# A change to a kernel

A Trainium2 kernel in Tile for eight cores. Each change is traced through the code before it is run; then its result is given, and at the end why.

## The inputs

From the reference program:

~~~python
D_MODEL = 1024
BATCH = 1
SEQ = 1024
DEPTH = 1
CTX_LEN = 256
GRID_W = 64
EPS = 1e-6
ATT_HEADS = 8
ATT_KV_HEADS = 2
ATT_GROUP = ATT_HEADS // ATT_KV_HEADS
ATT_HEAD_DIM = 64
WINDOW = 128
ATT_BLOCK = 128
ROPE_BASE = 10000.0
ROPE_AXIS_DIM = ATT_HEAD_DIM // 2
ML_HEADS = 4
ML_V_DIM = 128
ML_QK_DIM = 64
ML_CHUNK = 64
ML_CONV = 3
ATT_WIDTH = ATT_HEADS * ATT_HEAD_DIM
ATT_KV_WIDTH = ATT_KV_HEADS * ATT_HEAD_DIM
ML_WIDTH = ML_HEADS * ML_V_DIM
ML_QK_WIDTH = ML_HEADS * ML_QK_DIM
ML_GATES = 4 * ML_HEADS
MIX_WIDTH = ATT_WIDTH + ML_WIDTH
FFN_HIDDEN = -(-8 * D_MODEL // (3 * 256)) * 256
COLS = (ATT_WIDTH, ATT_KV_WIDTH, ATT_KV_WIDTH, ML_QK_WIDTH, ML_QK_WIDTH, ML_WIDTH, ML_WIDTH, ML_GATES)
IN_WIDTH = sum(COLS)
SPLIT_AT = tuple(sum(COLS[:i + 1]) for i in range(len(COLS) - 1))
kernel_name = 'hymba_style_mlstm_swa_sandwich_adaln_block'
_drawn_inputs = setup_float32
def setup_float32(seed: int = 0) -> dict:
    key = jax.random.key(0)
    ks = jax.random.split(key, 20)
    nrm = lambda k, shape, s: jax.random.normal(k, shape, jnp.float32) * s
    fgt = jnp.linspace(3.0, 6.0, ML_HEADS, dtype=jnp.float32)
    zh = jnp.zeros((ML_HEADS,), jnp.float32)
    gate_base = jnp.concatenate([zh, fgt, zh, fgt])
    return {
        'x': nrm(ks[0], (BATCH, SEQ, D_MODEL), 1.0),
        'c': nrm(ks[1], (BATCH, D_MODEL), 1.0),
        'ctx': nrm(ks[2], (BATCH, CTX_LEN, D_MODEL), 1.0),
        'c_ctx': nrm(ks[3], (D_MODEL,), 1.0),
        'w_ada': nrm(ks[4], (DEPTH, D_MODEL, 6 * D_MODEL), 0.5 * D_MODEL ** -0.5),
        'b_ada': nrm(ks[5], (DEPTH, 6 * D_MODEL), 0.02),
        'g_pre_mix': 1.0 + nrm(ks[6], (DEPTH, D_MODEL), 0.05),
        'w_in': nrm(ks[7], (DEPTH, D_MODEL, IN_WIDTH), D_MODEL ** -0.5),
        'w_conv_qk': nrm(ks[8], (DEPTH, ML_CONV, 2 * ML_QK_WIDTH), ML_CONV ** -0.5),
        'b_gates': gate_base[None, :] + nrm(ks[9], (DEPTH, ML_GATES), 0.1),
        'attn_sink': nrm(ks[10], (DEPTH, ATT_HEADS), 0.5),
        'g_mlstm_out': 1.0 + nrm(ks[11], (DEPTH, ML_WIDTH), 0.05),
        'w_out': nrm(ks[12], (DEPTH, MIX_WIDTH, D_MODEL), MIX_WIDTH ** -0.5),
        'g_post_mix': 1.0 + nrm(ks[13], (DEPTH, D_MODEL), 0.05),
        'g_pre_ffn': 1.0 + nrm(ks[14], (DEPTH, D_MODEL), 0.05),
        'w_ffn_in': nrm(ks[15], (DEPTH, D_MODEL, 2 * FFN_HIDDEN), D_MODEL ** -0.5),
        'w_ffn_out': nrm(ks[16], (DEPTH, FFN_HIDDEN, D_MODEL), FFN_HIDDEN ** -0.5),
        'g_post_ffn': 1.0 + nrm(ks[17], (DEPTH, D_MODEL), 0.05),
    }
def setup_float32(seed=0):
    import zlib
    import numpy as np
    out = dict(_drawn_inputs(seed))
    spreads = {}
    factors = {'g_pre_mix': 2.849,
     'attn_sink': 64.0,
     'g_mlstm_out': 4.108,
     'g_post_mix': 3.656,
     'g_pre_ffn': 2.853,
     'g_post_ffn': 3.802}
    for name, (base, spread) in spreads.items():
        noise = np.random.default_rng([zlib.crc32(name.encode()), seed]).standard_normal(out[name].shape)
        drawn = base * np.exp(spread * noise) if base else spread * noise
        out[name] = __import__('jax').numpy.asarray(drawn.astype(out[name].dtype))
    for name, factor in factors.items():
        out[name] = (out[name] * factor).astype(out[name].dtype)
    return out
def setup_inputs():
    return {k: jnp.asarray(v).astype(jnp.bfloat16) for k, v in setup_float32(0).items()}
~~~

## The kernel

This version passes the check below. Parts that the changes do not touch are left out, as marked.

~~~python
import math
import numpy as np
import concourse.bass as bass
from concourse import mybir
F32 = mybir.dt.float32
BF = mybir.dt.bfloat16
AF = mybir.ActivationFunctionType
ALU = mybir.AluOpType
AX = mybir.AxisListType
ALL8 = [list(range(8))]
EPS = 1e-6
NEG = -1.0e30
# ... lines 13 to 101 left out
def kernel(tc, ins, outs):
# ... lines 103 to 106 left out
    V, A, G, T, SY = nc.vector, nc.scalar, nc.gpsimd, nc.tensor, nc.sync
# ... lines 108 to 111 left out
    def dump(name, ap):
        if DUMP is not None:
            DUMP(nc, tc, name, ap)
# ... lines 115 to 119 left out
    with es:
        cp = es.enter_context(tc.tile_pool(name="const", bufs=1))
# ... lines 122 to 125 left out
        pool_now = [ep_cm.__enter__()]
        pp = es.enter_context(tc.tile_pool(name="psum", bufs=6, space=bass.MemoryType.PSUM))
        pl = es.enter_context(tc.tile_pool(name="psuml", bufs=2, space=bass.MemoryType.PSUM))
        es.enter_context(tc.manual_schedule())
        def ps(shape, dt=F32):
            return pp.tile(shape, dt, name="pb", tag="pb")
        def psl(shape, dt=F32):
            return pl.tile(shape, dt, name="pl", tag="pl")
# ... lines 134 to 137 left out
        def TE(shape, dt, name, **kw):
            return pool_now[0].tile(shape, dt, name=name, **kw)
        cv = T1([128, 2], BF, "cv")
        A.dma_start(out=cv[:, 0:1], in_=ins["c"][0, :].rearrange("(p o) -> p o", o=1))
        A.dma_start(out=cv[:, 1:2], in_=ins["c_ctx"][:].rearrange("(p o) -> p o", o=1))
        A.preload_act_table_set("natural_log_exp_and_others")
        wada1 = wslot([128, 2048])
# ... lines 145 to 152 stand in the diff
        SEL2 = cb[0:17, 128:130]
        SELG = cb[0:17, 130:258]
        SELB = cb[0:16, 258:358]
# ... lines 156 to 158 left out
        DLT = cb[:, 742:758]
        SELW = cb[:, 758:1270]
        edg = cp.tile([128, 4], F32, name="edg")
        rows = T1([28, 128], BF, "rows")
        wgt = T1([128, 8, 16], BF, "wgt")
        A.dma_start(out=rows[0:8, :], in_=ins["g_pre_mix"][0, :].rearrange("(k p) -> k p", p=128))
        A.dma_start(out=rows[8:16, :], in_=ins["g_pre_ffn"][0, :].rearrange("(k p) -> k p", p=128))
        A.dma_start(out=rows[16:28, :], in_=ins["w_conv_qk"][0, :, :].rearrange("t (j p) -> (t j) p", p=128))
        mall1 = TE([17, 2048], BF, "mall1")
        G.dma_start(out=mall1[16:17, :], in_=ins["b_ada"][:, 0:2048])
        bgc = T1([16, 1], BF, "bgc")
        G.dma_start(out=bgc[:], in_=ins["b_gates"][0, :].rearrange("(p o) -> p o", o=1))
        G.dma_start(out=wgt[:], in_=w_in[0, :, 2304:2320].rearrange("(k p) n -> p k n", p=128))
        silp = T1([128, 32], BF, "silp")
        G.memset(silp[:], 0.0)
        mhalf = cp.tile([128, 1], F32, name="mhalf")
        G.memset(mhalf[:], -0.5)
# ... lines 176 to 180 left out
        SY.dma_start(out=xm[:], in_=x[0, bass.ds(psy * 128, 128), :])
        SY.dma_start(out=xe[0:1, :], in_=x[0, bass.ds((psy * 128 + 1023) % 1024, 1), :])
        SY.dma_start(out=xe[1:2, :], in_=x[0, bass.ds((psy * 128 + 128) % 1024, 1), :])
        SY.dma_start(out=xc[0][:], in_=ctx[0, 0:128, :])
        SY.dma_start(out=edg[:], in_=etab[bass.ds(psy, 1), :, :].rearrange("o p f -> (o p) f"))
        last_x = SY.dma_start(out=xc[1][:], in_=ctx[0, 128:256, :])
        se = T1([128, 2], F32, "se")
        A.activation(out=se[:], in_=cv[:], func=AF.Exp, scale=-1.0)
        V.tensor_scalar(out=se[:], in0=se[:], scalar1=1.0, scalar2=None, op0=ALU.add)
        V.reciprocal(out=se[:], in_=se[:])
        V.tensor_tensor(out=silp[:, 0:2], in0=cv[:], in1=se[:], op=ALU.mult)
        modp1 = TE([128, 512], BF, "modp1")
        pa = ps([128, 512])
# ... lines 194 to 199 stand in the diff
            for q in range(4):
                inc += cc.remote_dma_broadcast_einops(mall1[0:16, 512 * q:512 * q + 512], modp1[32 * q:32 * q + 2, :], remote_sem=s0, repeat="R p f -> S (R p) f")
            cc.wait_inc(s0, inc, acquire=[mall1[0:16, :]])
# ... lines 203 to 219 left out
        def warm(n):
            t = ps([128, 512])
# ... lines 222 to 228 left out
        def sq(src, n, eng, dst=None):
            junk = TE([128, 1024], BF, "junk", tag="junk", bufs=2)
# ... lines 231 to 249 left out
        V.tensor_copy(out=rT[:], in_=pT[:])
# ... lines 251 to 253 left out
        V.tensor_copy(out=bgf[:, 0:1], in_=pbg[:])
# ... lines 255 to 269 left out
        pm = ps([128, 16, 2])
# ... lines 271 to 284 left out
        G.tensor_scalar(out=mqp[:, 0, :], in0=MF, scalar1=edg[:, 0:1], scalar2=None, op0=ALU.min)
        G.tensor_scalar(out=mqp[:, 1, :], in0=MB, scalar1=edg[:, 1:2], scalar2=None, op0=ALU.min)
        G.tensor_scalar(out=mqp[:, 2, :], in0=MB, scalar1=edg[:, 0:1], scalar2=None, op0=ALU.min)
        G.tensor_scalar(out=mqp[:, 3, :], in0=MF, scalar1=edg[:, 1:2], scalar2=None, op0=ALU.min)
        pc = cp.tile([36, 240], F32, name="pc")
# ... lines 290 to 296 left out
        rope = cp.tile([128, 2, 128], BF, name="rope")
# ... lines 298 to 300 left out
        wada2 = wslot([128, 4096])
        for h in range(2):
            big(wada2[:, 2048 * h:2048 * h + 2048], ins["w_ada"][0, :, 2048 + 2048 * h:4096 + 2048 * h])
        mall2 = T1([17, 4096], BF, "mall2")
        gp17 = T1([17, 2, 1024], BF, "gp17")
        sink = cp.tile([128, 8], BF, name="sink")
        gml = cp.tile([128, 512], BF, name="gml")
        SY.dma_start(out=sink[:], in_=ins["attn_sink"][0, :].partition_broadcast(128))
        SY.dma_start(out=gml[:], in_=ins["g_mlstm_out"][0, :].partition_broadcast(128))
        SY.dma_start(out=mall2[16:17, :], in_=ins["b_ada"][:, 2048:6144])
        SY.dma_start(out=gp17[:, 0, :], in_=ins["g_post_mix"][0, :].partition_broadcast(17))
        SY.dma_start(out=gp17[:, 1, :], in_=ins["g_post_ffn"][0, :].partition_broadcast(17))
        msh = T1([128, 3, 8], F32, "msh")
        msc = T1([128, 3, 8], F32, "msc")
        V.tensor_copy(out=msh[:, 0:2, :], in_=pm[:, 0:8, :].rearrange("p k w -> p w k"))
        V.scalar_tensor_tensor(out=msc[:, 0:2, :], in0=pm[:, 8:16, :].rearrange("p k w -> p w k"), scalar=1.0, in1=rT[:, 0:8].unsqueeze(1).to_broadcast([128, 2, 8]), op0=ALU.add, op1=ALU.mult)
# ... lines 317 to 319 left out
        hef = T1([128, 8, 2], F32, "hef")
        for k in range(4):
            V.tensor_scalar(out=hxm[:, k, :], in0=pxm[0][:, k, :], scalar1=msc[:, 0, k:k + 1], scalar2=msh[:, 0, k:k + 1], op0=ALU.mult, op1=ALU.add)
# ... lines 323 to 328 stand in the diff
            V.tensor_scalar(out=hcm[:, k, 128:256], in0=pxc[1][:, k, :], scalar1=msc[:, 1, k:k + 1], scalar2=msh[:, 1, k:k + 1], op0=ALU.mult, op1=ALU.add)
        pqk = {2: ps([128, 2, 130]), 0: ps([128, 2, 130])}
        for s in (2, 0):
# ... lines 332 to 334 left out
        pg = psl([100, 384])
# ... lines 336 to 343 left out
        ep_cm.__exit__(None, None, None)
        mid_cm = tc.tile_pool(name="mid", bufs=1)
        pool_now[0] = mid_cm.__enter__()
        rst = TE([36, 384], F32, "rst")
        cm = TE([36, 128], F32, "cm")
        scall = TE([36, 8, 2], F32, "scall")
# ... lines 350 to 352 left out
        st = TE([64, 9, 130], BF, "st")
        vat = TE([128, 5, 2, 65], BF, "vat")
        dgw = TE([128, 16, 112], BF, "dgw")
        on64 = cp.tile([128, 128], BF, name="on64")
        nmr = TE([128, 4, 128], BF, "nmr")
# ... lines 358 to 376 left out
        V.tensor_copy(out=qk[:, 2:4, :], in_=pqk[2][:])
        A.copy(out=qk[:, 0:2, :], in_=pqk[0][:])
        A.activation(out=az[:], in_=pg[64:100, :], func=AF.Abs, bias=bgf[64:100, 0:1])
        A.activation(out=az[:], in_=az[:], func=AF.Exp, scale=-1.0)
        A.activation(out=az[:], in_=az[:], func=AF.Ln, bias=1.0)
        A.preload_act_table_set("exp_and_others")
        V.tensor_scalar(out=mz[:], in0=pg[64:100, :], scalar1=bgf[64:100, 0:1], scalar2=0.0, op0=ALU.add, op1=ALU.min)
        pcv = {}
        for s in (2, 0):
            pcv[s] = ps([128, 2, 128])
# ... lines 387 to 389 left out
        pv = ps([128, 512])
        for k in range(8):
            T.matmul(pv[:], lhsT=hxm[:, k, :], rhs=wG2[1][:, k, :], start=(k == 0), stop=(k == 7))
        V.tensor_tensor(out=lfn[:], in0=az[:], in1=mz[:], op=ALU.subtract)
        bbn = TE([36, 384], F32, "bbn")
        V.tensor_tensor_scan(out=bbn[:], data0=rst[:], data1=lfn[:], initial=0.0, op0=ALU.mult, op1=ALU.add)
        ths = {}
        for s in (2, 0):
            ths[s] = rt.tile([128, 2, 128], F32, name="th", bufs=2)
            A.activation(out=ths[s][:], in_=pcv[s][:], func=AF.Tanh, scale=0.5)
        A.copy(out=va[:, :, 0:128], in_=pv[:].rearrange("p (h d) -> p h d", h=4))
        kr = TE([128, 128], BF, "kr")
# ... lines 402 to 407 stand in the diff
        A.copy(out=kr[:], in_=pkk[:, 0:128])
        pva = ps([128, 3, 128])
        for k in range(8):
            T.matmul(pva[:, 0, :], lhsT=hxm[:, k, :], rhs=wmix[:, k, 128:256], start=(k == 0), stop=(k == 7))
        A.copy(out=kvt[:, 128:256], in_=pva[:, 0, :])
        tot = TE([36, 2], F32, "tot")
        V.tensor_copy(out=tot[:], in_=bbn[:, 127:384:256])
        bw = slice(32, 36)
        for s, c in ((slice(0, 128), 0), (slice(128, 384), 1)):
            V.scalar_tensor_tensor(out=bbn[bw, s], in0=lfn[bw, s], scalar=tot[bw, c:c + 1], in1=bbn[bw, s], op0=ALU.add, op1=ALU.subtract)
        u = TE([36, 384], F32, "u")
        V.scalar_tensor_tensor(out=u[:], in0=pg[0:36, :], scalar=bgf[0:36, 0:1], in1=bbn[:], op0=ALU.add, op1=ALU.add)
        pkr = ps([128, 128])
# ... lines 421 to 427 left out
        V.tensor_reduce(out=mx2[:, 0:1], in_=u[:, 0:128], axis=AX.X, op=ALU.max)
        V.tensor_reduce(out=mx2[:, 1:2], in_=u[:, 128:384], axis=AX.X, op=ALU.max)
        k1 = TE([128, 128], BF, "k1")
        k2 = TE([128, 128], BF, "k2")
        V.tensor_tensor(out=k1[:], in0=kr[:], in1=rope[:, 0, :], op=ALU.mult)
        V.tensor_scalar(out=mx2[:, 1:2], in0=mx2[:, 1:2], scalar1=0.0, scalar2=None, op0=ALU.max)
        V.tensor_tensor(out=k2[:], in0=pkr[:], in1=rope[:, 1, :], op=ALU.mult)
        nb = TE([36, 2], F32, "nb")
        V.tensor_scalar(out=nb[:], in0=mx2[:], scalar1=-1.0, scalar2=LN32, op0=ALU.mult, op1=ALU.add)
        V.tensor_tensor(out=kvt[:, 0:128], in0=k1[:], in1=k2[:], op=ALU.add)
# ... lines 438 to 457 stand in the diff
        V.tensor_tensor(out=mct[:], in0=mx2[:, 1:2], in1=tot[:, 1:2], op=ALU.subtract)
        pTB = ps([64, 4], BF)
        T.transpose(pTB[:, 0:3], rowsB[:], I_b[0:3, 0:3])
        wcB = TE([64, 3], F32, "wcB")
        V.tensor_copy(out=wcB[:], in_=pTB[:, 0:3])
        cdgB = TE([64, 3, 64], BF, "cdgB")
        V.tensor_tensor(out=cdgB[:], in0=I_b[0:64, 0:64].unsqueeze(1).to_broadcast([64, 3, 64]), in1=wcB[:].unsqueeze(2).to_broadcast([64, 3, 64]), op=ALU.mult)
        V.scalar_tensor_tensor(out=qT[:], in0=ths[0][:], scalar=1.0, in1=pcv[0][:], op0=ALU.add, op1=ALU.mult)
        hB = pte % 4
        pkc = ps([64, 256])
        for k in range(8):
            T.matmul(pkc[:], lhsT=wG2[0][:, k, bass.ds(hB * 64 + 256, 64)], rhs=hcm[:, k, :], start=(k == 0), stop=(k == 7))
        A.copy(out=kpad[:, 1:257], in_=pkc[:])
        A.copy(out=ka[:, 0:256], in_=pkk[:, 128:384])
        pkt = ps([128, 2, 128], BF)
        for j in range(2):
            T.transpose(pkt[:, j, :], kT[:, j, :], I_b)
        ptk = psl([128, 18])
        oh8 = pc[0:36, 232:240]
        noh8 = pc[0:36, 224:232]
# ... lines 478 to 482 left out
        V.tensor_copy(out=wtk[:], in_=ptk[:, 0:10])
# ... lines 484 to 487 left out
        V.tensor_scalar(out=utok[:], in0=ptk[:, 10:18], scalar1=LN32, scalar2=None, op0=ALU.add)
# ... lines 489 to 492 left out
        A.activation(out=thc[:], in_=pcb[:], func=AF.Tanh, scale=0.5)
        A.copy(out=vat[:, 0:3, :, 0:64], in_=pva[:].rearrange("p c (g d) -> p c g d", g=2))
# ... lines 495 to 498 left out
        A.copy(out=vc[:, :, 0:128], in_=pvc[:])
        kcb = TE([64, 256], BF, "kcb")
        V.scalar_tensor_tensor(out=kcb[:], in0=thc[:], scalar=1.0, in1=pcb[:], op0=ALU.add, op1=ALU.mult)
        qa = TE([128, 4, 128], BF, "qa")
# ... lines 503 to 507 left out
        A.activation(out=qa[:], in_=pqa[:], func=AF.Copy, scale=0.125)
        psts = []
        for b in range(3):
            hds = range(3 * b, min(3 * b + 3, 8))
            pst = ps([64, 3, 129])
# ... lines 513 to 515 left out
        pct = ps([128, 2, 64], BF)
        for c in range(2):
            T.transpose(pct[:, c, :], kcb[:, 128 * c:128 * c + 128], I_b[0:64, 0:64])
        kwc = TE([128, 2, 64], BF, "kwc")
        V.tensor_tensor(out=kwc[:], in0=pct[:], in1=wtk[:, 8:10].unsqueeze(2).to_broadcast([128, 2, 64]), op=ALU.mult)
        V.tensor_copy(out=st[:, 0:3, 0:129], in_=psts[0][:])
        A.copy(out=st[:, 3:6, 0:129], in_=psts[1][:])
        psc = ps([64, 129])
        for c in range(2):
            T.matmul(psc[:], lhsT=kwc[:, c, :], rhs=vc[:, c, :], start=(c == 0), stop=(c == 1))
# ... lines 526 to 537 stand in the diff
            t = wslot([128, 8, 2, 256])
            for u_ in range(2):
                big(t[:, :, u_, :], kp(ins["w_ffn_in"][0, :, 2816 * u_ + 256 * i:2816 * u_ + 256 * i + 256]))
# ... lines 541 to 546 left out
                big(t[:, 2 * h:2 * h + 2, :], kp(ins["w_ffn_out"][0, 512 * i + 256 * h:512 * i + 256 * h + 256, :]))
            wfo.append(t)
        pqr = ps([128, 4, 128])
# ... lines 550 to 570 stand in the diff
        esk = TE([128, 2, 4], F32, "esk")
        hv = [slice(0, 64), slice(64, 128)]
        sl, sx = {}, {}
        sinkv = sink[:].rearrange("p (g j) -> p g j", g=2)
        def kblk(c):
            return kvt[:, 0:128] if c == 0 else ka[:, 128 * c - 128:128 * c]
        def q_scores(b):
            for j in (2 * b, 2 * b + 1):
                for g in range(2):
                    sl[g, j] = ps([128, 384])
                    T.matmul(sl[g, j][:, 128:256], lhsT=I_b, rhs=mqp[:, 0, :], start=True, stop=False)
                    T.matmul(sl[g, j][:, 256:384], lhsT=I_b, rhs=mqp[:, 1, :], start=False, stop=False)
                for g in range(2):
                    T.matmul(sl[g, j][:, 0:128], lhsT=qr[hv[g], j, :], rhs=kvt[hv[g], 0:128], start=False, stop=False)
                for g in range(2):
                    T.matmul(sl[g, j][:, 128:384], lhsT=qr[hv[g], j, :], rhs=ka[hv[g], 256:512], start=False, stop=True)
            for g in range(2):
                sx[g, b] = ps([128, 2, 256])
            for j in (2 * b, 2 * b + 1):
                for g in range(2):
                    T.matmul(sx[g, b][:, j % 2, :], lhsT=qr[hv[g], j, :], rhs=ka[hv[g], 0:256], start=True, stop=True)
        def q_max(b):
            for j in (2 * b, 2 * b + 1):
                for g in range(2):
                    V.tensor_reduce(out=mx[:, 0, g, j:j + 1], in_=sl[g, j][:], axis=AX.X, op=ALU.max)
                    yield
            for g in range(2):
                V.tensor_reduce(out=mx[:, 1, g, 2 * b:2 * b + 2], in_=sx[g, b][:], axis=AX.X, op=ALU.max)
                yield
        def q_neg(b):
            bs = slice(2 * b, 2 * b + 2)
            V.tensor_tensor(out=m1[:, :, bs], in0=mx[:, 0, :, bs], in1=mx[:, 1, :, bs], op=ALU.max)
            yield
            V.tensor_tensor(out=m1[:, :, bs], in0=m1[:, :, bs], in1=sinkv[:, :, bs], op=ALU.max)
            yield
            V.tensor_scalar(out=nm[:, :, bs], in0=m1[:, :, bs], scalar1=-1.0, scalar2=None, op0=ALU.mult)
# ... lines 607 to 620 stand in the diff
                pts[g, b] = TE([128, 5, 2, 128], BF, f"pt{g}{b}")
        def k_probs(b):
            bs = slice(2 * b, 2 * b + 2)
            for cs in ((0, 1), (3, 4), (2,)):
                t = {}
                for g in range(2):
                    t[g] = ps([128, len(cs), 2, 128])
                    if cs[0] == 3:
                        for i, c in enumerate(cs):
                            T.matmul(t[g][:, i], lhsT=I_b, rhs=mqp[:, c - 1, :].unsqueeze(1).to_broadcast([128, 2, 128]), start=(i == 0), stop=False)
                for i, c in enumerate(cs):
                    for g in range(2):
                        T.matmul(t[g][:, i], lhsT=kblk(c)[hv[g]], rhs=qr[hv[g], bs, :], start=(cs[0] != 3 and i == 0), stop=False)
                    for g in range(2):
                        T.matmul(t[g][:, i], lhsT=on64[hv[g], :], rhs=nmr[hv[g], bs, :], start=False, stop=(i == len(cs) - 1))
                for g in range(2):
                    A.activation(out=pts[g, b][:, cs[0]:cs[0] + len(cs)], in_=t[g][:], func=AF.Exp)
        att = TE([128, 512], BF, "att")
        attv = att[:].rearrange("p (g j d) -> p g j d", g=2, j=4)
        def p_values(b):
            po = psl([128, 2, 2, 65])
            for g in range(2):
                for jj in range(2):
                    for c in range(5):
                        T.matmul(po[:, g, jj, :], lhsT=pts[g, b][:, c, jj, :], rhs=vat[:, c, g, :], start=(c == 0), stop=(c == 4))
            bs = slice(2 * b, 2 * b + 2)
            dn = rt.tile([128, 2, 2], F32, name="dn")
            V.tensor_tensor(out=dn[:], in0=po[:, :, :, 64], in1=esk[:, :, bs], op=ALU.add)
# ... lines 649 to 729 stand in the diff
            pr = hv[h % 2]
# ... lines 731 to 746 stand in the diff
                hd = 4 * d + h
# ... lines 748 to 765 stand in the diff
            for j in range(2):
                for u_ in range(2):
                    for a in range(4):
# ... lines 769 to 776 stand in the diff
                pnum[d, e] = ps([128, 2, 129])
                for j in range(2):
                    T.matmul(pnum[d, e][:, j, :], lhsT=pwt[:, 4 * d + 2 * j + e, :], rhs=va[:, 2 * j + e, :], start=(j == 0), stop=False)
        for d in range(2):
# ... lines 781 to 835 stand in the diff
        pool_now[0] = es.enter_context(tc.tile_pool(name="late", bufs=1))
        hsl = [slice(0, 512), slice(512, 1024)]
        s2 = TE([128, 2], F32, "s2")
        sp = TE([128, 2], F32, "sp")
        sy = TE([128, 2], F32, "sy")
# ... lines 841 to 843 left out
        for j in range(2):
            jk = rt.tile([128, 512], BF, name="junk3", bufs=2)
            A.activation(out=jk[:], in_=pmx[j][:], func=AF.Square, scale=1.0 / 32, accum_out=s2[:, j:j + 1])
            V.tensor_tensor(out=y[:, hsl[j]], in0=pmx[j][:], in1=gg[:, 0, hsl[j]], op=ALU.mult)
# ... lines 848 to 854 stand in the diff
            jk = rt.tile([128, 512], BF, name="junk3", bufs=2)
            A.activation(out=jk[:], in_=x1[:, hsl[j]], func=AF.Square, scale=1.0 / 32, accum_out=sy[:, j:j + 1])
# ... lines 857 to 863 stand in the diff
        pxh = [psl([128, 4, 128], BF), psl([128, 4, 128], BF)]
        V.tensor_scalar(out=x1n[:, hsl[0]], in0=x1[:, hsl[0]], scalar1=r, scalar2=None, op0=ALU.mult)
        A.activation(out=x1n[:, hsl[1]], in_=x1[:, hsl[1]], func=AF.Identity, scale=r)
        for k in range(8):
            T.transpose(pxh[k // 4][:, k % 4, :], x1n[:, 128 * k:128 * k + 128], I_b)
        for k in range(4):
            V.tensor_scalar(out=h2[:, k, :], in0=pxh[0][:, k, :], scalar1=msc[:, 2, k:k + 1], scalar2=msh[:, 2, k:k + 1], op0=ALU.mult, op1=ALU.add)
            A.activation(out=h2[:, 4 + k, :], in_=pxh[1][:, k, :], func=AF.Identity, scale=msc[:, 2, 4 + k:5 + k], bias=msh[:, 2, 4 + k:5 + k])
        A.preload_act_table(AF.Silu)
        actT = TE([128, 22, 128], BF, "actT")
        for i in range(11):
            pf = ps([128, 2, 2, 128])
# ... lines 876 to 882 left out
        for j in range(2):
            pgg = ps([128, 512])
# ... lines 885 to 900 left out
        A.activation(out=r, in_=sf[:, 2:3], func=AF.Ln, bias=sf[:, 3:4])
        A.activation(out=r, in_=r, func=AF.Exp, scale=-0.5)
# ... lines 903 to 905 left out
        with tc.collective(replica_groups=ALL8, shared_outs=[every[0][:], every[1][:]], sems=2) as cc:
            for j in range(2):
                inc = cc.remote_dma_broadcast_einops(every[j][:], x2[:, 512 * j:512 * j + 512], remote_sem=cc.sems[j], repeat="R p f -> S p R f")
                cc.wait_inc(cc.sems[j], inc, acquire=[every[j][:]])
# ... lines 910 to 912 left out
~~~

## The check

Each version is built for the chip and then run in the instruction-level simulator with its race detector on. The run must end, and the outputs must be finite and agree with the reference within bounds. A version can fail by a data race, a semaphore race, a deadlock, NaN or inf, wrong values, a read of memory that it has not written, or a refusal by the build. The simulator fills memory that was never written with NaN and refuses most reads of bytes that still belong to an earlier tile. Tile gives a tile its slot at its first write; tiles of one tag take their slots in the order in which the code first writes them, while other ready work may be reordered; a deadlock over slots is found when the kernel is built.

## Change 1, to the kernel above

~~~diff
--- before.py
+++ after.py
@@ -145,8 +145,6 @@
         SY.dma_start(out=wada1[:, 0:1024], in_=ins["w_ada"][0, :, 0:1024])
         SY.dma_start(out=wada1[:, 1024:2048], in_=ins["w_ada"][0, :, 1024:2048])
         psy = SY.partition_id()
-        pte = T.partition_id()
-        pdv = V.partition_id()
         cb = cp.tile([128, 1270], BF, name="cb")
         A.dma_start(out=cb[:, 0:614], in_=cpack[:, 0:614])
         I_b = cb[:, 0:128]
@@ -194,6 +192,7 @@
         for q in range(4):
             T.matmul(pa[32 * q:32 * q + 32, :], lhsT=silp[:], rhs=wada1[:, 512 * q:512 * q + 512], start=True, stop=True, tile_position=(0, 32 * q))
         V.tensor_copy(out=modp1[:], in_=pa[:])
+        pte = T.partition_id()
         with tc.collective(replica_groups=ALL8, shared_outs=[mall1[0:16, :]], sems=1) as cc:
             (s0,) = cc.sems
             inc = 0
@@ -323,6 +322,7 @@
             A.activation(out=hxm[:, 4 + k, :], in_=pxm[1][:, k, :], func=AF.Identity, scale=msc[:, 0, 4 + k:5 + k], bias=msh[:, 0, 4 + k:5 + k])
         V.tensor_tensor(out=hef[:], in0=pxe[:], in1=msc[:, 0, :].unsqueeze(2).to_broadcast([128, 8, 2]), op=ALU.mult)
         V.tensor_tensor(out=hef[:], in0=hef[:], in1=msh[:, 0, :].unsqueeze(2).to_broadcast([128, 8, 2]), op=ALU.add)
+        pdv = V.partition_id()
         V.tensor_tensor(out=hed[:], in0=hef[:], in1=edg[:, 2:4].unsqueeze(1).to_broadcast([128, 8, 2]), op=ALU.mult)
         for k in range(8):
             A.activation(out=hcm[:, k, 0:128], in_=pxc[0][:, k, :], func=AF.Identity, scale=msc[:, 1, k:k + 1], bias=msh[:, 1, k:k + 1])
@@ -402,6 +402,7 @@
         ka = TE([128, 512], BF, "ka")
         kvt = TE([128, 256], BF, "kvt")
         ekv = TE([128, 8, 256], BF, "ekv")
+        rcv = TE([128, 4, 1170], BF, "rcv")
         pkk = ps([128, 384])
         for k in range(8):
             T.matmul(pkk[:, 0:128], lhsT=wmix[:, k, 0:128], rhs=hxm[:, k, :], start=(k == 0), stop=(k == 7))
@@ -438,20 +439,18 @@
         wrow = TE([36, 384], F32, "wrow")
         A.activation(out=wrow[:, 0:128], in_=u[:, 0:128], func=AF.Exp, bias=nb[:, 0:1])
         A.activation(out=wrow[:, 128:384], in_=u[:, 128:384], func=AF.Exp, bias=nb[:, 1:2])
-        with tc.collective(replica_groups=ALL8, shared_outs=[ekv[:]], sems=1) as cc:
-            (s0,) = cc.sems
-            inc = cc.remote_dma_broadcast_einops(ekv[:], kvt[:], remote_sem=s0, repeat="R p f -> S p R f")
-            cc.wait_inc(s0, inc, acquire=[ekv[:]])
+        cc_cm = tc.collective(replica_groups=ALL8, shared_outs=[ekv[:], scall[:], rcv[:], mall2[0:16, :]], sems=4)
+        cc = cc_cm.__enter__()
+        inc = cc.remote_dma_broadcast_einops(ekv[:], kvt[:], remote_sem=cc.sems[0], repeat="R p f -> S p R f")
+        cc.wait_inc(cc.sems[0], inc, acquire=[ekv[:]])
         sclx = TE([36, 2], F32, "sclx")
         mct = TE([36, 1], F32, "mct")
         V.tensor_scalar(out=sclx[:, 0:1], in0=tot[:, 0:1], scalar1=-1.0, scalar2=None, op0=ALU.mult)
         V.tensor_tensor(out=sclx[:, 1:2], in0=mx2[:, 0:1], in1=tot[:, 0:1], op=ALU.subtract)
-        with tc.collective(replica_groups=ALL8, shared_outs=[scall[:]], sems=1) as cc:
-            (s0,) = cc.sems
-            inc = 0
-            for q in (slice(0, 4), bw):
-                inc += cc.remote_dma_broadcast_einops(scall[q], sclx[q], remote_sem=s0, repeat="R p f -> S p R f")
-            cc.wait_inc(s0, inc, acquire=[scall[:]])
+        inc = 0
+        for q in (slice(0, 4), bw):
+            inc += cc.remote_dma_broadcast_einops(scall[q], sclx[q], remote_sem=cc.sems[1], repeat="R p f -> S p R f")
+        cc.wait_inc(cc.sems[1], inc, acquire=[scall[:]])
         qT = TE([128, 2, 128], BF, "qT")
         kT = TE([128, 2, 128], BF, "kT")
         V.scalar_tensor_tensor(out=kT[:], in0=ths[2][:], scalar=1.0, in1=pcv[2][:], op0=ALU.add, op1=ALU.mult)
@@ -526,12 +525,11 @@
         A.copy(out=st[:, 6:8, 0:129], in_=psts[2][:, 0:2, :])
         V.tensor_copy(out=st[:, 8, 0:129], in_=psc[:])
         dump("st", st[:])
-        rcv = TE([128, 4, 1170], BF, "rcv")
-        with tc.collective(replica_groups=ALL8, shared_outs=[rcv[:]], sems=1) as cc:
-            (s0,) = cc.sems
-            inc = cc.remote_dma_broadcast_einops(rcv[:], st[:].rearrange("p a f -> p (a f)"), remote_sem=s0, repeat="R (a b) f -> S (R b) a f", sizes={"a": 4, "b": 16})
-            cc.wait_inc(s0, inc, acquire=[rcv[:]])
+        inc = cc.remote_dma_broadcast_einops(rcv[:], st[:].rearrange("p a f -> p (a f)"), remote_sem=cc.sems[2], repeat="R (a b) f -> S (R b) a f", sizes={"a": 4, "b": 16})
+        cc.wait_inc(cc.sems[2], inc, acquire=[rcv[:]])
         rcvv = rcv[:].rearrange("p a (s f) -> p a s f", s=9)
+        V.tensor_tensor_scan(out=cm[0:4, :], data0=u[0:4, 0:128], data1=u[0:4, 0:128], initial=-3.0e38, op0=ALU.max, op1=ALU.max)
+        V.tensor_tensor_scan(out=cm[bw, ::-1], data0=u[bw, 127::-1], data1=u[bw, 127::-1], initial=-3.0e38, op0=ALU.max, op1=ALU.max)
         wo = [slab(ins["w_out"][0, :, 512 * i:512 * i + 512]) for i in range(2)]
         wfi = []
         for i in range(11):
@@ -550,21 +548,77 @@
         T.matmul(pqr[:], lhsT=PERM, rhs=qa[:], start=True, stop=True)
         r1 = TE([128, 4, 128], BF, "r1")
         r2 = TE([128, 4, 128], BF, "r2")
-        V.tensor_tensor(out=r1[:], in0=qa[:], in1=rope[:, 0, :].unsqueeze(1).to_broadcast([128, 4, 128]), op=ALU.mult)
-        V.tensor_tensor(out=r2[:], in0=pqr[:], in1=rope[:, 1, :].unsqueeze(1).to_broadcast([128, 4, 128]), op=ALU.mult)
         qr = TE([128, 4, 128], BF, "qr")
-        V.tensor_tensor(out=qr[:], in0=r1[:], in1=r2[:], op=ALU.add)
+        lw = TE([36, 9], F32, "lw")
+        mi = TE([36, 1], F32, "mi")
+        at = TE([36, 128], F32, "at")
+        wi = TE([36, 128], BF, "wi")
+        flr = TE([36, 128], F32, "flr")
+        wx = TE([36, 9], F32, "wx")
+        wxb = TE([36, 2, 128], F32, "wxb")
+        tmp9 = TE([36, 9, 8], F32, "tmp9")
+        def weave(*gens):
+            gens = list(gens)
+            while gens:
+                for g_ in list(gens):
+                    try:
+                        next(g_)
+                    except StopIteration:
+                        gens.remove(g_)
+        def stab():
+            V.tensor_tensor(out=tmp9[:], in0=pc[:, 8:80].rearrange("p (a b) -> p a b", a=9), in1=scall[:, :, 0].unsqueeze(1).to_broadcast([36, 9, 8]), op=ALU.mult)
+            yield
+            V.tensor_reduce(out=lw[:], in_=tmp9[:], axis=AX.X, op=ALU.add)
+            yield
+            V.tensor_tensor(out=lw[:], in0=lw[:], in1=pc[:, 80:89], op=ALU.add)
+            yield
+            V.tensor_tensor(out=lw[:, 0:8], in0=lw[:, 0:8], in1=scall[:, :, 1], op=ALU.add)
+            V.tensor_tensor(out=lw[:, 8:9], in0=lw[:, 8:9], in1=mct[:], op=ALU.add)
+            yield
+            V.tensor_reduce(out=mi[:], in_=lw[:], axis=AX.X, op=ALU.max)
+            yield
+            V.tensor_scalar(out=lw[:], in0=lw[:], scalar1=mi[:], scalar2=None, op0=ALU.subtract)
+            A.activation(out=wx[:], in_=lw[:], func=AF.Exp)
+            V.tensor_scalar(out=at[:], in0=cm[:], scalar1=mi[:], scalar2=None, op0=ALU.max)
+            A.activation(out=wi[:], in_=at[:], func=AF.Exp, scale=-1.0, bias=mi[:])
+            yield
+            V.tensor_tensor(out=flr[:], in0=bbn[:, 0:128], in1=at[:], op=ALU.subtract)
+            yield
+            V.tensor_scalar(out=flr[:], in0=flr[:], scalar1=87.0, scalar2=None, op0=ALU.min)
+            A.activation(out=flr[:], in_=flr[:], func=AF.Exp)
+            V.tensor_copy(out=wxb[:, 0, :].rearrange("p (c l) -> p c l", c=8), in_=wx[:, 0:8].unsqueeze(2).to_broadcast([36, 8, 16]))
+            yield
+            V.tensor_scalar(out=wxb[:, 1, :], in0=pc[:, 96:224], scalar1=wx[:, 8:9], scalar2=None, op0=ALU.mult)
+            yield
+        def rotate():
+            V.tensor_tensor(out=r1[:], in0=qa[:], in1=rope[:, 0, :].unsqueeze(1).to_broadcast([128, 4, 128]), op=ALU.mult)
+            yield
+            V.tensor_tensor(out=r2[:], in0=pqr[:], in1=rope[:, 1, :].unsqueeze(1).to_broadcast([128, 4, 128]), op=ALU.mult)
+            yield
+            V.tensor_tensor(out=qr[:], in0=r1[:], in1=r2[:], op=ALU.add)
+            yield
+            for i, nbk in enumerate(((pdv + 7) % 8, (pdv + 1) % 8)):
+                V.tensor_copy(out=ka[:, 256 + 128 * i:384 + 128 * i], in_=ekv[:, bass.ds(nbk, 1), 0:128].rearrange("p o f -> p (o f)"))
+                V.tensor_copy(out=vat[:, 3 + i, :, 0:64], in_=ekv[:, bass.ds(nbk, 1), 128:256].rearrange("p o (g d) -> p (o g) d", g=2))
+                yield
+        weave(rotate(), stab())
+        modp2 = TE([128, 2, 512], BF, "modp2")
+        for h in range(2):
+            pa2 = psl([128, 512])
+            for q in range(4):
+                T.matmul(pa2[32 * q:32 * q + 32, :], lhsT=silp[:], rhs=wada2[:, 1024 * q + 512 * h:1024 * q + 512 * h + 512], start=True, stop=True, tile_position=(0, 32 * q))
+            A.copy(out=modp2[:, h, :], in_=pa2[:])
+        inc = 0
+        for q in range(4):
+            inc += cc.remote_dma_broadcast_einops(mall2[0:16, 1024 * q:1024 * q + 1024], modp2[32 * q:32 * q + 2, :, :].rearrange("p a f -> p (a f)"), remote_sem=cc.sems[3], repeat="R p f -> S (R p) f")
+        cc.wait_inc(cc.sems[3], inc, acquire=[mall2[0:16, :]])
+        cc_cm.__exit__(None, None, None)
         pmo = ps([128, 512])
         for k in range(8):
             T.matmul(pmo[:], lhsT=hxm[:, k, :], rhs=wG1[:, k, :], start=(k == 0), stop=(k == 7))
         og = TE([128, 512], F32, "og")
         A.activation(out=og[:], in_=pmo[:], func=AF.Tanh, scale=0.5)
         A.preload_act_table_set("natural_log_exp_and_others")
-        for i, nbk in enumerate(((pdv + 7) % 8, (pdv + 1) % 8)):
-            V.tensor_copy(out=ka[:, 256 + 128 * i:384 + 128 * i], in_=ekv[:, bass.ds(nbk, 1), 0:128].rearrange("p o f -> p (o f)"))
-            V.tensor_copy(out=vat[:, 3 + i, :, 0:64], in_=ekv[:, bass.ds(nbk, 1), 128:256].rearrange("p o (g d) -> p (o g) d", g=2))
-        V.tensor_tensor_scan(out=cm[0:4, :], data0=u[0:4, 0:128], data1=u[0:4, 0:128], initial=-3.0e38, op0=ALU.max, op1=ALU.max)
-        V.tensor_tensor_scan(out=cm[bw, ::-1], data0=u[bw, 127::-1], data1=u[bw, 127::-1], initial=-3.0e38, op0=ALU.max, op1=ALU.max)
         mx = TE([128, 2, 2, 4], F32, "mx")
         m1 = TE([128, 2, 4], F32, "m1")
         nm = TE([128, 2, 4], BF, "nm")
@@ -607,14 +661,15 @@
             yield
             V.tensor_tensor(out=esk[:, :, bs], in0=sinkv[:, :, bs], in1=nm[:, :, bs], op=ALU.add)
             yield
-        def q_rows(b):
+        def q_rows(b, second):
             pn = []
             for g in range(2):
                 pn.append(ps([65, 2, 128]))
                 for jj in range(2):
                     T.matmul(pn[g][64 * g:64 * g + 1, jj, :], lhsT=nm[:, g, 2 * b + jj:2 * b + jj + 1], rhs=I_b, start=True, stop=True)
             A.copy(out=nmr[0:1, 2 * b:2 * b + 2, :], in_=pn[0][0:1])
-            A.copy(out=nmr[64:65, 2 * b:2 * b + 2, :], in_=pn[1][64:65])
+            second(out=nmr[64:65, 2 * b:2 * b + 2, :], in_=pn[1][64:65])
+            A.activation(out=esk[:, :, 2 * b:2 * b + 2], in_=esk[:, :, 2 * b:2 * b + 2], func=AF.Exp)
         pts = {}
         for g in range(2):
             for b in range(2):
@@ -649,81 +704,30 @@
             V.reciprocal(out=dn[:], in_=dn[:])
             for g in range(2):
                 V.tensor_tensor(out=attv[:, g, bs, :], in0=po[:, g, :, 0:64], in1=dn[:, g].unsqueeze(2).to_broadcast([128, 2, 64]), op=ALU.mult)
-        lw = TE([36, 9], F32, "lw")
-        mi = TE([36, 1], F32, "mi")
-        at = TE([36, 128], F32, "at")
-        wi = TE([36, 128], BF, "wi")
-        flr = TE([36, 128], F32, "flr")
-        wx = TE([36, 9], F32, "wx")
-        wxb = TE([36, 2, 128], F32, "wxb")
-        def stab():
-            tmp9 = TE([36, 9, 8], F32, "tmp9")
-            V.tensor_tensor(out=tmp9[:], in0=pc[:, 8:80].rearrange("p (a b) -> p a b", a=9), in1=scall[:, :, 0].unsqueeze(1).to_broadcast([36, 9, 8]), op=ALU.mult)
-            yield
-            V.tensor_reduce(out=lw[:], in_=tmp9[:], axis=AX.X, op=ALU.add)
-            yield
-            V.tensor_tensor(out=lw[:], in0=lw[:], in1=pc[:, 80:89], op=ALU.add)
-            yield
-            V.tensor_tensor(out=lw[:, 0:8], in0=lw[:, 0:8], in1=scall[:, :, 1], op=ALU.add)
-            V.tensor_tensor(out=lw[:, 8:9], in0=lw[:, 8:9], in1=mct[:], op=ALU.add)
-            yield
-            V.tensor_reduce(out=mi[:], in_=lw[:], axis=AX.X, op=ALU.max)
-            yield
-            V.tensor_scalar(out=lw[:], in0=lw[:], scalar1=mi[:], scalar2=None, op0=ALU.subtract)
-            A.activation(out=wx[:], in_=lw[:], func=AF.Exp)
-            V.tensor_scalar(out=at[:], in0=cm[:], scalar1=mi[:], scalar2=None, op0=ALU.max)
-            A.activation(out=wi[:], in_=at[:], func=AF.Exp, scale=-1.0, bias=mi[:])
-            yield
-            V.tensor_tensor(out=flr[:], in0=bbn[:, 0:128], in1=at[:], op=ALU.subtract)
-            yield
-            V.tensor_scalar(out=flr[:], in0=flr[:], scalar1=87.0, scalar2=None, op0=ALU.min)
-            A.activation(out=flr[:], in_=flr[:], func=AF.Exp)
-            V.tensor_copy(out=wxb[:, 0, :].rearrange("p (c l) -> p c l", c=8), in_=wx[:, 0:8].unsqueeze(2).to_broadcast([36, 8, 16]))
-            V.tensor_scalar(out=wxb[:, 1, :], in0=pc[:, 96:224], scalar1=wx[:, 8:9], scalar2=None, op0=ALU.mult)
-            yield
-        def weave(*gens):
-            gens = list(gens)
-            while gens:
-                for g_ in list(gens):
-                    try:
-                        next(g_)
-                    except StopIteration:
-                        gens.remove(g_)
         q_scores(0)
-        weave(q_max(0), stab())
-        modp2 = TE([128, 2, 512], BF, "modp2")
-        for h in range(2):
-            pa2 = psl([128, 512])
-            for q in range(4):
-                T.matmul(pa2[32 * q:32 * q + 32, :], lhsT=silp[:], rhs=wada2[:, 1024 * q + 512 * h:1024 * q + 512 * h + 512], start=True, stop=True, tile_position=(0, 32 * q))
-            A.copy(out=modp2[:, h, :], in_=pa2[:])
-        with tc.collective(replica_groups=ALL8, shared_outs=[mall2[0:16, :]], sems=1) as cc:
-            (s0,) = cc.sems
-            inc = 0
-            for q in range(4):
-                inc += cc.remote_dma_broadcast_einops(mall2[0:16, 1024 * q:1024 * q + 1024], modp2[32 * q:32 * q + 2, :, :].rearrange("p a f -> p (a f)"), remote_sem=s0, repeat="R p f -> S (R p) f")
-            cc.wait_inc(s0, inc, acquire=[mall2[0:16, :]])
-        epst = cp.tile([128, 1], F32, name="epst")
-        G.memset(epst[:], EPS)
-        G.tensor_scalar(out=og[:], in0=og[:], scalar1=1.0, scalar2=None, op0=ALU.add)
-        G.tensor_tensor(out=og[:], in0=og[:], in1=gml[:], op=ALU.mult)
-        for i, v in enumerate((0, 3)):
-            G.tensor_tensor(out=mall2[:, 1024 * v:1024 * v + 1024], in0=mall2[:, 1024 * v:1024 * v + 1024], in1=gp17[:, i, :], op=ALU.mult)
+        weave(q_max(0))
         weave(q_neg(0))
-        A.activation(out=esk[:, :, 0:2], in_=esk[:, :, 0:2], func=AF.Exp)
-        q_scores(1)
         pw = psl([128, 24])
         T.matmul(pw[:, 0:8], lhsT=wxb[:, 0, :], rhs=oh8, start=True, stop=True)
         T.matmul(pw[:, 8:16], lhsT=wxb[:, 1, :], rhs=oh8, start=True, stop=True)
         T.matmul(pw[:, 16:24], lhsT=flr[:], rhs=oh8, start=True, stop=True)
         wpk = TE([128, 24], F32, "wpk")
         A.copy(out=wpk[:], in_=pw[:])
+        G.tensor_tensor(out=dgw[:, :, 48:64], in0=DLT.unsqueeze(1).to_broadcast([128, 16, 16]), in1=wpk[:, 0:16].unsqueeze(2).to_broadcast([128, 16, 16]), op=ALU.mult)
+        G.tensor_scalar(out=og[:], in0=og[:], scalar1=1.0, scalar2=None, op0=ALU.add)
+        G.tensor_tensor(out=og[:], in0=og[:], in1=gml[:], op=ALU.mult)
+        epst = cp.tile([128, 2], F32, name="epst")
+        G.memset(epst[:, 0:1], EPS)
+        G.memset(epst[:, 1:2], -math.log(2.0))
+        for i, v in enumerate((0, 3)):
+            G.tensor_tensor(out=mall2[:, 1024 * v:1024 * v + 1024], in0=mall2[:, 1024 * v:1024 * v + 1024], in1=gp17[:, i, :], op=ALU.mult)
         pwi = psl([128, 2, 2, 128])
         for d in range(2):
             for j in range(2):
                 T.matmul(pwi[:, d, j, :], lhsT=SELW[0:36, 128 * (2 * d + j):128 * (2 * d + j) + 128], rhs=wi[:], start=True, stop=True)
         qw = TE([128, 2, 2, 128], BF, "qw")
-        G.tensor_tensor(out=dgw[:, :, 48:64], in0=DLT.unsqueeze(1).to_broadcast([128, 16, 16]), in1=wpk[:, 0:16].unsqueeze(2).to_broadcast([128, 16, 16]), op=ALU.mult)
+        ew = TE([128, 8, 128], F32, "ew")
+        pwt = TE([128, 8, 128], BF, "pwt")
         pse = [ps([128, 2, 128]), ps([128, 2, 128])]
         pss = TE([128, 2, 2, 128], F32, "pss")
         for h in range(4):
@@ -731,16 +735,7 @@
             T.matmul(pse[h % 2][:, h // 2, :], lhsT=kT[pr, h // 2, :], rhs=qT[pr, h // 2, :], start=True, stop=True)
         for e in range(2):
             A.copy(out=pss[:, :, e, :], in_=pse[e][:])
-        def scaled_q():
-            yield
-            yield
-            V.tensor_tensor(out=qw[:], in0=pwi[:], in1=qT[:].unsqueeze(1).to_broadcast([128, 2, 2, 128]), op=ALU.mult)
-            yield
-        weave(q_max(1), scaled_q())
-        q_rows(0)
-        ew = TE([128, 8, 128], F32, "ew")
-        pwt = TE([128, 8, 128], BF, "pwt")
-        def intra_w(d):
+        for d in range(2):
             pe = ps([128, 4, 128])
             T.matmul(pe[:], lhsT=I_b, rhs=(MF if d == 0 else MB).unsqueeze(1).to_broadcast([128, 4, 128]), start=True, stop=False)
             for h in range(4):
@@ -748,18 +743,19 @@
                 T.matmul(pe[:, h, :], lhsT=noh8[:, hd:hd + 1].to_broadcast([36, 128]), rhs=at[:], start=False, stop=(h == 3))
             for h in range(4):
                 A.activation(out=ew[:, 4 * d + h, :], in_=pe[:, h, :], func=AF.Exp, bias=utok[:, 4 * d + h:4 * d + h + 1])
-        def intra_p():
+        def intra():
+            yield
+            V.tensor_tensor(out=qw[:], in0=pwi[:], in1=qT[:].unsqueeze(1).to_broadcast([128, 2, 2, 128]), op=ALU.mult)
+            yield
+            yield
             for d in range(2):
                 V.tensor_tensor(out=pwt[:, 4 * d:4 * d + 4, :], in0=pss[:].rearrange("p j e t -> p (j e) t"), in1=ew[:, 4 * d:4 * d + 4, :], op=ALU.mult)
                 yield
+        q_scores(1)
+        weave(q_max(1), intra())
+        weave(q_neg(1))
+        q_rows(0, A.copy)
         k_probs(0)
-        intra_w(0)
-        intra_w(1)
-        weave(q_neg(1))
-        A.activation(out=esk[:, :, 2:4], in_=esk[:, :, 2:4], func=AF.Exp)
-        q_rows(1)
-        weave(intra_p())
-        k_probs(1)
         cin = TE([128, 4, 129], BF, "cin")
         for d in range(2):
             pi = ps([128, 2, 129])
@@ -769,8 +765,8 @@
                         for e in range(2):
                             hd = 4 * d + 2 * j + e
                             T.matmul(pi[hv[e], j, :], lhsT=dgw[:, 8 * u_ + hd, 48 - 16 * a:112 - 16 * a], rhs=rcvv[:, a, 8 if u_ else hd, 0:129], start=(u_ == 0 and a == 0), stop=(u_ == 1 and a == 3))
-            (A.copy if d else V.tensor_copy)(out=cin[:, 2 * d:2 * d + 2, :], in_=pi[:])
-        p_values(0)
+            V.tensor_copy(out=cin[:, 2 * d:2 * d + 2, :], in_=pi[:])
+        q_rows(1, V.tensor_copy)
         pnum = {}
         for d in range(2):
             for e in range(2):
@@ -781,55 +777,57 @@
             for j in range(2):
                 for e in range(2):
                     T.matmul(pnum[d, e][:, j, :], lhsT=qw[hv[e], d, j, :], rhs=cin[hv[e], 2 * d + j, :], start=False, stop=(j == 1))
-        p_values(1)
-        mixT = cp.tile([128, 8, 128], BF, name="mixT")
-        den = TE([128, 2, 2, 2], F32, "den")
+        dab = TE([128, 2, 2, 2], F32, "dab")
+        flt = wpk[:, 16:24].rearrange("p (d j e) -> p d j e", d=2, j=2)
         for d in range(2):
             for e in range(2):
-                A.activation(out=den[:, d, :, e], in_=pnum[d, e][:, :, 128], func=AF.Abs)
-        dab = TE([128, 8], F32, "dab")
-        V.tensor_tensor(out=dab[:], in0=den[:].rearrange("p d j e -> p (d j e)"), in1=wpk[:, 16:24], op=ALU.max)
+                V.scalar_tensor_tensor(out=dab[:, d, :, e], in0=pnum[d, e][:, :, 128], scalar=-1.0, in1=pnum[d, e][:, :, 128], op0=ALU.mult, op1=ALU.max)
+        V.tensor_tensor(out=dab[:], in0=dab[:], in1=flt, op=ALU.max)
         V.reciprocal(out=dab[:], in_=dab[:])
-        dump("att", att[:])
-        pm1 = psl([128, 4, 128], BF)
-        for j in range(4):
-            T.transpose(pm1[:, j, :], att[:, 128 * j:128 * j + 128], I_b)
+        dabv = dab[:].rearrange("p d j e -> p (d j e)")
         hh = TE([128, 4, 128], F32, "hh")
         hs = TE([128, 4], F32, "hs")
         for h in range(4):
-            A.activation(out=hh[:, h, :], in_=pnum[0, h % 2][:, h // 2, 0:128], func=AF.Copy, scale=dab[:, h:h + 1])
+            V.tensor_scalar(out=hh[:, h, :], in0=pnum[0, h % 2][:, h // 2, 0:128], scalar1=dabv[:, h:h + 1], scalar2=None, op0=ALU.mult)
         for h in range(4):
-            V.scalar_tensor_tensor(out=hh[:, h, :], in0=pnum[1, h % 2][:, h // 2, 0:128], scalar=dab[:, 4 + h:5 + h], in1=hh[:, h, :], op0=ALU.mult, op1=ALU.add)
+            V.scalar_tensor_tensor(out=hh[:, h, :], in0=pnum[1, h % 2][:, h // 2, 0:128], scalar=dabv[:, 4 + h:5 + h], in1=hh[:, h, :], op0=ALU.mult, op1=ALU.add)
+        k_probs(1)
+        for h in range(4):
             junk = rt.tile([128, 128], BF, name="junk2")
-            A.activation(out=junk[:], in_=hh[:, h, :], func=AF.Square, scale=128.0 ** -0.5, accum_out=hs[:, h:h + 1])
-        V.tensor_copy(out=mixT[:, 0:4, :], in_=pm1[:])
+            V.scalar_tensor_tensor(out=junk[:], in0=hh[:, h, :], scalar=1.0 / 128, in1=hh[:, h, :], op0=ALU.mult, op1=ALU.mult, accum_out=hs[:, h:h + 1])
+        A.activation(out=hs[:], in_=hs[:], func=AF.Ln, bias=epst[:, 0:1])
+        A.activation(out=hs[:], in_=hs[:], func=AF.Exp, scale=-0.5, bias=epst[:, 1:2])
+        p_values(0)
+        mixT = cp.tile([128, 8, 128], BF, name="mixT")
+        ml = TE([128, 512], BF, "ml")
+        pm2 = psl([128, 4, 128], BF)
+        for h in range(4):
+            V.scalar_tensor_tensor(out=ml[:, 128 * h:128 * h + 128], in0=hh[:, h, :], scalar=hs[:, h:h + 1], in1=og[:, 128 * h:128 * h + 128], op0=ALU.mult, op1=ALU.mult)
+        p_values(1)
+        for h in range(4):
+            T.transpose(pm2[:, h, :], ml[:, 128 * h:128 * h + 128], I_b)
+        A.copy(out=mixT[:, 4:8, :], in_=pm2[:])
+        dump("ml", ml[:])
         pmx = [ps([128, 512]), ps([128, 512])]
         for j in range(2):
-            for k in range(4):
-                T.matmul(pmx[j][:], lhsT=mixT[:, k, :], rhs=wo[j][:, k, :], start=(k == 0), stop=False)
-        pm = psl([128, 16])
+            for k in range(4, 8):
+                T.matmul(pmx[j][:], lhsT=mixT[:, k, :], rhs=wo[j][:, k, :], start=(k == 4), stop=False)
+        dump("att", att[:])
+        pm1 = ps([128, 4, 128], BF)
+        for j in range(4):
+            T.transpose(pm1[:, j, :], att[:, 128 * j:128 * j + 128], I_b)
+        V.tensor_copy(out=mixT[:, 0:4, :], in_=pm1[:])
+        pm = ps([128, 16])
         for vk in range(16):
             T.matmul(pm[:, vk:vk + 1], lhsT=mall2[:, 1024 + 128 * vk:1152 + 128 * vk], rhs=SEL2[:, 0:1], start=True, stop=True)
         gg = cp.tile([128, 2, 1024], BF, name="gg")
-        pgg = [ps([128, 512]), ps([128, 512])]
         for j in range(2):
-            T.matmul(pgg[j][:], lhsT=SELG, rhs=mall2[:, 512 * j:512 * j + 512], start=True, stop=True)
-        A.activation(out=hs[:], in_=hs[:], func=AF.Ln, bias=epst[:])
-        A.activation(out=hs[:], in_=hs[:], func=AF.Exp, scale=-0.5)
-        hs2 = TE([128, 4], F32, "hs2")
-        V.tensor_scalar(out=hs2[:], in0=hs[:], scalar1=0.5, scalar2=None, op0=ALU.mult)
-        ml = TE([128, 512], BF, "ml")
-        pm2 = psl([128, 4, 128], BF)
-        for h in range(4):
-            V.scalar_tensor_tensor(out=ml[:, 128 * h:128 * h + 128], in0=hh[:, h, :], scalar=hs2[:, h:h + 1], in1=og[:, 128 * h:128 * h + 128], op0=ALU.mult, op1=ALU.mult)
-            T.transpose(pm2[:, h, :], ml[:, 128 * h:128 * h + 128], I_b)
+            pgg = ps([128, 512])
+            T.matmul(pgg[:], lhsT=SELG, rhs=mall2[:, 512 * j:512 * j + 512], start=True, stop=True)
+            A.copy(out=gg[:, 0, 512 * j:512 * j + 512], in_=pgg[:])
         for j in range(2):
-            A.copy(out=gg[:, 0, 512 * j:512 * j + 512], in_=pgg[j][:])
-        dump("ml", ml[:])
-        V.tensor_copy(out=mixT[:, 4:8, :], in_=pm2[:])
-        for j in range(2):
-            for k in range(4, 8):
-                T.matmul(pmx[j][:], lhsT=mixT[:, k, :], rhs=wo[j][:, k, :], start=False, stop=(k == 7))
+            for k in range(4):
+                T.matmul(pmx[j][:], lhsT=mixT[:, k, :], rhs=wo[j][:, k, :], start=False, stop=(k == 3))
         V.tensor_copy(out=msh[:, 2, :], in_=pm[:, 0:8])
         V.scalar_tensor_tensor(out=msc[:, 2, :], in0=pm[:, 8:16], scalar=1.0, in1=rT[:, 8:16], op0=ALU.add, op1=ALU.mult)
         mid_cm.__exit__(None, None, None)
@@ -848,7 +846,7 @@
         rr = TE([128, 2], F32, "rr")
         r = rr[:, 0:1]
         V.tensor_tensor(out=s2[:, 0:1], in0=s2[:, 0:1], in1=s2[:, 1:2], op=ALU.add)
-        A.activation(out=r, in_=s2[:, 0:1], func=AF.Ln, bias=epst[:])
+        A.activation(out=r, in_=s2[:, 0:1], func=AF.Ln, bias=epst[:, 0:1])
         A.activation(out=r, in_=r, func=AF.Exp, scale=-0.5)
         for j in range(2):
             V.scalar_tensor_tensor(out=x1[:, hsl[j]], in0=y[:, hsl[j]], scalar=r, in1=xm[:, hsl[j]], op0=ALU.mult, op1=ALU.add)
@@ -857,7 +855,7 @@
         dump("x1", x1[:])
         V.tensor_tensor(out=sy[:, 0:1], in0=sy[:, 0:1], in1=sy[:, 1:2], op=ALU.add)
         r = rr[:, 1:2]
-        A.activation(out=r, in_=sy[:, 0:1], func=AF.Ln, bias=epst[:])
+        A.activation(out=r, in_=sy[:, 0:1], func=AF.Ln, bias=epst[:, 0:1])
         A.activation(out=r, in_=r, func=AF.Exp, scale=-0.5)
         x1n = TE([128, 1024], BF, "x1n")
         h2 = TE([128, 8, 128], BF, "h2")
~~~

### Trace

1. The diff, hunk by hunk.
 - a: `pte` and `pdv` lose their early `partition_id()` lines.
 - b: `pte` is read after `modp1`.
 - c: `pdv` is read between two `hef`/`hed` instructions.
 - d: `rcv` [128,4,1170] BF is declared earlier, in `mid`.
 - e: one collective with `sems=4` over `ekv`, `scall`, `rcv` and `mall2[0:16]` replaces separate ones; `sems[0]` and `sems[1]` are used here.
 - f: the `rcv` send uses `sems[2]`; the two `cm` scans move up.
 - g: `weave`, `stab` and `rotate` move ahead of `pmo`; the `modp2` matmuls (psl) and the `mall2` send (`sems[3]`) follow, then the collective exits.
 - h: `q_rows` gets a copy engine and the `esk` Exp.
 - i: the block from `q_scores(0)` to `pmx` is rewritten: `epst` [128,2], `pe` via `ps`, `intra`, `dab`, `hh`, `hs` on Vector, `ml` before `att`, `pm` and `pm1` in `ps`.
 - j, k: `epst[:, 0:1]` becomes the bias of two later Ln calls.

2. Are the partition ids read before use? `hB = pte % 4` follows `pte` in code. `rotate()` uses `pdv` long after hunk c. Lines 203 to 219 and 255 to 319 are left out, so earlier uses there cannot be excluded; every printed use is later.

3. Can a merged semaphore be met by the wrong increments? `sems[0]` carries only `ekv`, `sems[1]` sums the two `scall` slices `slice(0, 4)` and `bw`, `sems[2]` only `rcv`, `sems[3]` four `mall2` pieces. Each wait takes its own `inc`, and `inc = 0` resets before each sum. No semaphore has two phases.

4. Does any send read unwritten source? `kvt` columns 0:128 come from `k1+k2`, columns 128:256 from `A.copy(out=kvt[:, 128:256]...)`; both precede the send. `sclx` columns 0 and 1 are written just above. `st[:, 8, 0:129]` is copied before `sems[2]`. `modp2[:, h, :]` is filled for h=0 and h=1 before `sems[3]`. The printed lines cover only `st` columns 0:129 of 130.

5. Is everything `stab` reads ready? `mct` is formed by `V.tensor_tensor(out=mct[:]...)` soon after the `scall` wait; `cm` is scanned in hunk f, before `weave`; `bbn` is final once `u` is formed. `lw`, `mi`, `at`, `wx`, `wxb` and `tmp9` are declared ahead of the generators. `wx` feeds `wxb` through Scalar, and Tile places that semaphore. `rotate` writes `qr`, `ka[:, 256:512]` and `vat[:, 3:5]` before `q_scores(0)` reads them.

6. Activation tables: the Exp calls of `stab` and the Tanh of `og` run under `exp_and_others`; the set is switched after `og`. Later Exp and Ln calls lie in `natural_log_exp_and_others`, which the Trainium skill's page "ScalarE: Activation LUTs" says holds both.

7. Tag `pb`, 6 slots. `pmo` is freed by the Tanh. `q_scores(0)`: four `sl`, two `sx`, so six; `weave(q_max(0))` frees them. Then two `pse` and two `pe`, all read by Scalar (`pss`, `ew`) before `q_scores(1)` takes six again. `q_max(1)` frees those. `q_rows(0)` takes two, `k_probs(0)` six in three pairs, each pair read by Exp. `pi` takes two, `q_rows(1)` two, `pnum` four. `pnum` is read by `dab` and `hh`, printed before `k_probs(1)`, so its six tiles wait only on earlier Vector work. Finally `pmx` (2), `pm1`, `pm`, `pgg` twice: `pgg` two makes six at once. No cycle.

8. Tag `pl`, 2 slots: two `pa2` freed by Scalar, `pw` freed by `wpk`, `pwi` freed by `qw` in `intra`. `pm2` is declared before `p_values(1)`, yet its first write is the transpose after it, so the order is `po(0)`, `po(1)`, `pm2`. `pm2` needs `po(0)` released, and the Vector reads in `p_values(0)` precede `ml`. Closed.

9. Does accumulation survive in shared banks? `pnum[d, e]` is 2×129 fp32, 1032 bytes, in one bank: j=0 starts, j=1 does not and overwrites cleared bits, then `qw` matmuls add. `pmx` starts at k=4 and ends at k=3 of the second loop; nothing else starts in those banks.

10. Normalisation arithmetic: `hs` = sum of `hh*hh/128`, where `128.0 ** -0.5` squared gave the same. Exp of `-0.5*ln(v) - ln 2` gives `0.5/sqrt(v)`, which replaces `hs2`. `epst[:, 1:2]` is memset to `-math.log(2.0)` before use. Whether `accum_out` of this Vector form adds is not shown by a printed line.

11. Operands of the new `q_rows(1, V.tensor_copy)`: input `pn[1][64:65]` is one PSUM operand, output SBUF at partition 64. Legal. `hh` takes `pnum[...]` with `hh` from SBUF as in1: one PSUM tensor. `qw` takes `pwi` and `qT`: one PSUM tensor.

12. Operands of the new `dab`: `V.scalar_tensor_tensor(out=dab[:, d, :, e], in0=pnum[d, e][:, :, 128], scalar=-1.0, in1=pnum[d, e][:, :, 128], op0=ALU.mult, op1=ALU.max)`. Shapes agree: both inputs and the output are [128,2]. But `pnum[d, e] = ps([128, 2, 129])`, so in0 and in1 are both tensor inputs in PSUM. Is that allowed when they name the same bytes? The skill's page "PSUM — Partial Sum Buffer" says a Vector instruction may take at most one tensor input from PSUM, that a second reads as zeros with no error on the chip, and exempts only pointer scalars and two match pairs. This form is neither, so nothing exempts it.

13. Followed on: trip d=0, e=0 would give max(-n, 0) in place of |n|; for n = 5 that is 0, and `V.tensor_tensor(out=dab[:], in0=dab[:], in1=flt, op=ALU.max)` leaves only the floor. The middle trip (1,0) and last (1,1) do the same. The removed code used `A.activation(..., func=AF.Abs)` with a single PSUM input, so the limit was not met before. The skill does not say whether the builder tests this.

14. Space: `rcv`, `tmp9` and the stabiliser tiles only move inside `mid`; `den` and `hs2` go, `epst` grows by 4 bytes per partition. Negligible.

15. Weighing: scheduling, semaphores and slots close on printed lines. The certain fault is the pair of PSUM inputs in the `dab` loop, present on all four trips. If the build enforces the operand rule, refusal comes first; if it lets the instruction through and the zero read is modelled, wrong values follow; if neither, the version would pass. A refusal by the build is the likeliest forecast, wrong values next.

Verdict before the run: the build refuses it (chance of passing: 20 in 100).

### Result

The version was refused by the build.

~~~text
AssertionError: scalar_tensor_tensor: in0 and in1 cannot both be in PSUM; an instruction reads at most one non-scalar input from PSUM (copy one to SBUF first)
~~~

## Trying a fix

Steps 12 and 13 found this fault: the refused `scalar_tensor_tensor` is the `dab` one, whose `in0` and `in1` are both `pnum[d, e][:, :, 128]`. A repair must put one operand in SBUF; `dab` can hold that copy itself. No other printed Vector instruction pairs two PSUM inputs.

~~~diff
--- before.py
+++ after.py
@@ -782,5 +782,6 @@
         for d in range(2):
             for e in range(2):
-                V.scalar_tensor_tensor(out=dab[:, d, :, e], in0=pnum[d, e][:, :, 128], scalar=-1.0, in1=pnum[d, e][:, :, 128], op0=ALU.mult, op1=ALU.max)
+                V.tensor_copy(out=dab[:, d, :, e], in_=pnum[d, e][:, :, 128])
+                V.scalar_tensor_tensor(out=dab[:, d, :, e], in0=pnum[d, e][:, :, 128], scalar=-1.0, in1=dab[:, d, :, e], op0=ALU.mult, op1=ALU.max)
         V.tensor_tensor(out=dab[:], in0=dab[:], in1=flt, op=ALU.max)
         V.reciprocal(out=dab[:], in_=dab[:])
~~~

Each `dab` slice first receives n, then max(-n, n) = |n| from one PSUM and one SBUF input. Output and `in1` name the same [128, 2] elements, so the in-place form is elementwise. No tile or slot is added. The remaining risk is what the refusal hid: the `accum_out` form of `scalar_tensor_tensor` for `hs`, the open collective over four buffers, and the slot order of the rewritten block. None shows a definite fault in the printed lines. Chance of passing: 70 in 100.

The patched version passed the check.

The run confirms that one SBUF input is enough for the build and that the outputs agree with the reference; the patched version was not run on a chip. The patch cures the fault, since the zero-reading second PSUM input is gone. It adds four Vector copies, one per trip, adds no wait on another engine, and keeps the absolute value on Vector as the change wanted. An SBUF copy is not the only repair, although the try says that one "must put one operand in SBUF": the removed `A.activation(..., func=AF.Abs)`, with its single PSUM input, keeps the rule as well. No other printed place needs mending.

## Why change 1 failed

The rule that decides the case counts the non-scalar inputs of one instruction that lie in PSUM: at most one, by the message and by the Trainium skill's PSUM page alike. Two operands that name the same bytes are still two inputs, and a constant scalar does not change the count. Before the change, the Scalar `AF.Abs` took a single input, so this step could not break the rule.

On a chip. The build refuses this version, so no program exists and nothing reaches a chip.

The trace in hindsight. Step 12 decided it, by counting the PSUM inputs and finding no exemption. Step 7 is false where it says of `k_probs(1)` that "its six tiles wait only on earlier Vector work": the six `pb` tiles before it are four of `pnum`, read by Vector, and two `pn` of `q_rows(1)`, and `pn[0]` is read by `A.copy`, on Scalar. No cycle follows from that. The message settles the doubt in steps 13 and 15 over whether the build tests the rule. The patched version keeps the `accum_out` line, so its agreement with the reference settles step 10's doubt; steps 2 and 4 rested partly on left-out lines, and so did step 6 for the last `AF.Ln` and `AF.Exp`, which come after `A.preload_act_table(AF.Silu)`. Step 2 is also false where it says that lines 255 to 319 are left out: lines 270, 285 to 289, 297 and 301 to 316 are printed. Step 5 is false where it has `q_scores(0)` read `vat`: that function reads `qr`, `kvt`, `ka`, `mqp` and `I_b`, and the printed reader of `vat` is `p_values`. The fault does not depend on any of these slips.

To carry over. When an elementwise step on a matmul result is rewritten from a one-input Scalar activation into a two-input Vector instruction, count the tensor inputs that lie in PSUM; using the same tile twice still counts as two.
